# A change to a kernel

A Trainium2 kernel in Tile. Each change is traced through the code before it is run; then its result is given, and at the end why.

## The inputs

From the reference program:

~~~python
D_MODEL = 1024
BATCH = 1
SEQ = 1024
DEPTH = 2
MIX_WIDTH = D_MODEL
ATTN_WIDTH = MIX_WIDTH // 2
POOL_WIDTH = MIX_WIDTH - ATTN_WIDTH
HEAD_DIM = 64
N_HEADS = ATTN_WIDTH // HEAD_DIM
N_KV_HEADS = 2
GROUP = N_HEADS // N_KV_HEADS
KV_WIDTH = N_KV_HEADS * HEAD_DIM
WINDOW = 128
BLOCK = 128
ROT_DIM = HEAD_DIM // 4
ROPE_THETA = 500000.0
POOL_WINDOWS = (2, 4, 8, 16)
N_POOL_GROUPS = len(POOL_WINDOWS)
POOL_GROUP_WIDTH = POOL_WIDTH // N_POOL_GROUPS
IN_WIDTH = ATTN_WIDTH + 2 * KV_WIDTH + POOL_WIDTH
D_FF = ((int(np.ceil(8 * D_MODEL / 3)) + 255) // 256) * 256
N_MOD = 6
EPS = 1e-6
NEG_INF = -1e30
kernel_name = "hybrid_swa_sink_pool_swiglu_block"
_drawn_inputs = setup_inputs
def setup_inputs(seed: int = 0) -> dict:
    key = jax.random.key(seed)
    ks = jax.random.split(key, 20)
    f32 = jnp.float32
    def nrm(k, shape, scale):
        return jax.random.normal(k, shape, f32) * scale
    x = jax.random.normal(ks[0], (BATCH, SEQ, D_MODEL), f32)
    c = jax.random.normal(ks[1], (BATCH, D_MODEL), f32)
    offsets = jax.random.randint(ks[2], (BATCH, 1), 0, 4096, dtype=jnp.int32)
    positions = (offsets + jnp.arange(SEQ, dtype=jnp.int32)[None, :]).astype(jnp.int32)
    return {
        "x": x,
        "c": c,
        "positions": positions,
        "ada_w": nrm(ks[3], (DEPTH, D_MODEL, N_MOD * D_MODEL), D_MODEL ** -0.5),
        "ada_b": nrm(ks[4], (DEPTH, N_MOD * D_MODEL), 0.02),
        "w_in": nrm(ks[5], (DEPTH, D_MODEL, IN_WIDTH), D_MODEL ** -0.5),
        "b_in": nrm(ks[6], (DEPTH, IN_WIDTH), 0.02),
        "sinks": nrm(ks[7], (DEPTH, N_HEADS), 1.0),
        "pool_w": nrm(ks[8], (DEPTH, N_POOL_GROUPS, POOL_GROUP_WIDTH, POOL_GROUP_WIDTH), POOL_GROUP_WIDTH ** -0.5),
        "pool_scale": 1.0 + nrm(ks[9], (DEPTH, POOL_WIDTH), 0.1),
        "w_out": nrm(ks[10], (DEPTH, MIX_WIDTH, D_MODEL), MIX_WIDTH ** -0.5),
        "w_gate": nrm(ks[11], (DEPTH, D_MODEL, D_FF), D_MODEL ** -0.5),
        "w_up": nrm(ks[12], (DEPTH, D_MODEL, D_FF), D_MODEL ** -0.5),
        "w_down": nrm(ks[13], (DEPTH, D_FF, D_MODEL), D_FF ** -0.5),
        "g_pre_mix": 1.0 + nrm(ks[14], (DEPTH, D_MODEL), 0.02),
        "g_post_mix": 1.0 + nrm(ks[15], (DEPTH, D_MODEL), 0.02),
        "g_pre_ffn": 1.0 + nrm(ks[16], (DEPTH, D_MODEL), 0.02),
        "g_post_ffn": 1.0 + nrm(ks[17], (DEPTH, D_MODEL), 0.02),
    }
def setup_inputs(seed=0):
    import zlib
    import numpy as np
    out = dict(_drawn_inputs(seed))
    spreads = {}
    factors = {'b_in': 4.744,
     'sinks': 8.0,
     'g_pre_mix': 4.015,
     'g_post_mix': 3.755,
     'g_pre_ffn': 3.639,
     'g_post_ffn': 4.664}
    for name, (base, spread) in spreads.items():
        noise = np.random.default_rng([zlib.crc32(name.encode()), seed]).standard_normal(out[name].shape)
        drawn = base * np.exp(spread * noise) if base else spread * noise
        out[name] = __import__('jax').numpy.asarray(drawn.astype(out[name].dtype))
    for name, factor in factors.items():
        out[name] = (out[name] * factor).astype(out[name].dtype)
    return out
~~~

## The kernel

This version passes the check below. Parts that the changes do not touch are left out, as marked.

~~~python
import math
from contextlib import ExitStack
import numpy as np
import concourse.bass as bass
import concourse.tile as tile
from concourse import mybir
from concourse.masks import make_identity
from concourse._compat import with_exitstack
F32 = mybir.dt.float32
F32R = mybir.dt.float32r
BF16 = mybir.dt.bfloat16
I32 = mybir.dt.int32
AF = mybir.ActivationFunctionType
ALU = mybir.AluOpType
PSUM = bass.MemoryType.PSUM
DRAM = bass.MemoryType.DRAM
P = 128
S = 1024
D = 1024
DEPTH = 2
NH = 8
NKV = 2
GRP = NH // NKV
HD = 64
ATT = NH * HD
KVW = NKV * HD
QK = ATT + KVW
QKV = ATT + 2 * KVW
POOLW = D - ATT
INW = QKV + POOLW
DFF = 2816
NFF = DFF // P
NPAIR = NFF // 2
KD = D // P
T = 512
NT = T // P
NHALF = S // T
WINDOWS = (2, 4, 8, 16)
HALO = 16
STEP = 12 * T
SW = 192
UW = 576
EPS = 1e-6
THETA = 500000.0
ROT = HD // 4
RH = ROT // 2
NEG = -1e30
SCALE = HD ** -0.5
RSQRT_MAGIC = 1597463007.0
ROUND_MAGIC = 12582912.0
def two_pi_parts():
    parts, rest = [], 2.0 * math.pi
    for _ in range(6):
        step = 2.0 ** (math.floor(math.log2(rest)) - 5)
        part = math.floor(rest / step) * step
        parts.append(part)
        rest -= part
    parts.append(float(np.float32(rest)))
    return parts
@with_exitstack
def hybrid_decoder_kernel(
# ... lines 62 to 77 left out
    g_pre_mix: bass.AP,
    g_post_mix: bass.AP,
    g_pre_ffn: bass.AP,
    g_post_ffn: bass.AP,
    out: bass.AP,
):
    nc = tc.nc
    const = ctx.enter_context(tc.tile_pool(name="const", bufs=1))
    small = ctx.enter_context(tc.tile_pool(name="small", bufs=1))
    sb = ctx.enter_context(tc.tile_pool(name="sb", bufs=1))
    ps = ctx.enter_context(tc.tile_pool(name="ps", bufs=1, space=PSUM))
    dr = ctx.enter_context(tc.tile_pool(name="dr", bufs=1, space=DRAM))
    const.tile([P, 32], F32, name="fill")
    ident_r = const.tile([P, P], F32R, name="ident")
    const.tile([P, 56], F32, name="fill2")
    SMALL = dict(junk=1, st=9, rs=8, ss=4, halo=8, rows=1, cols=2, colp=4, sk=2)
    SHARED = dict(hT=8, fn=4, raw=2, hi=3, lo=3, sa=2, sb=2, ar=2, ada=1, ph=3, G=1)
    REGIONS = dict(
        mix=dict(cfa=2, cfb=2, qkv=5, bqkv=1, uT=4, pt=2, vz=5, qT=1, pth=4, pwh=1, pwl=1),
        up=dict(t2=8, t1=8, t3=8, b22=8, t4=8),
        down=dict(one_b21=1, two_b21=5, one_b12=1, two_b12=5, one_b22=1, two_b22=5, bh=5, bl=2),
    )
    now = {}
    def region(name):
        if "pool" in now:
            now.pop("pool").release()
        if name:
            now.update(name=name, pool=tc.alloc_tile_pool(name=name, bufs=1, reuse_waits="tile"))
    def t_(tag, shape, dt=F32):
        if tag in SMALL:
            return small.tile(shape, dt, tag=tag, name=tag, bufs=SMALL[tag])
        if tag in SHARED:
            return sb.tile(shape, dt, tag=tag, name=tag, bufs=SHARED[tag])
        return now["pool"].tile(shape, dt, tag=tag, name=tag, bufs=REGIONS[now["name"]][tag])
    WIDE = dict(raw=2048, hi=1024, lo=1024)
    def part(tag, n=512):
        tile_, used = now.get(tag, (None, WIDE[tag]))
        if used + n > WIDE[tag]:
            tile_, used = t_(tag, [P, WIDE[tag]], F32 if tag == "raw" else F32R), 0
        now[tag] = (tile_, used + n)
        return tile_[:, used : used + n]
    region("mix")
    def acc_bank():
        return ps.tile([P, 512], F32, tag="acc", name="acc", bufs=4)
    def msc_bank():
        return ps.tile([P, 512], F32, tag="msc", name="msc", bufs=3)
    eye = t_("G", [P, D])[:, :P]
    make_identity(nc, eye)
    NB = S // P
    pos_i = const.tile([P, NB], I32, name="pos_i")
    nc.gpsimd.dma_start(pos_i, positions[0].rearrange("(t p) -> p t", p=P))
    ones_r = const.tile([P, 1], F32R, name="ones_r")
    picks = const.tile([P, 7], F32R, name="picks")
    c_raw = const.tile([P, KD], F32, name="c_raw")
    c_act = const.tile([P, KD], F32, name="c_act")
    ident_made = nc.vector.tensor_copy(ident_r, eye)
    ident = ident_r.bitcast(F32)
    ones = t_("pt", [P, P])
    nc.vector.memset(ones, 1.0)
    nc.vector.tensor_copy(ones_r, ones[:, 0:1])
    ones = ones_r.bitcast(F32)
    pick_row = t_("pth", [P, 7])
    nc.vector.memset(pick_row, 0.0)
    nc.vector.memset(pick_row[:, 3:4], 1.0)
    nc.vector.tensor_copy(picks, pick_row)
    own = const.tile([P, P], F32, name="own")
# ... lines 144 to 146 left out
        fill=0.0, base=0, channel_multiplier=1,
    )
    tpos = const.tile([P, HALO], I32, name="tpos")
    nc.gpsimd.iota(tpos, pattern=[[1, HALO]], base=1, channel_multiplier=0)
    rcnt = const.tile([P, len(WINDOWS), HALO], F32, name="rcnt")
# ... lines 152 to 157 left out
    cos_t = const.tile([P, NB, ROT], F32, name="cos_t")
    sin_t = const.tile([P, NB, ROT], F32, name="sin_t")
    ang = t_("pt", [P, NB, RH])
    turns = t_("pt", [P, NB, RH])
    pos_f = const.tile([P, NB], F32, name="pos_f")
# ... lines 163 to 182 left out
    def rotary_tables(prev):
        for table in (sin_t, cos_t):
            after(nc.scalar.activation(table, table, AF.Sin), prev)
    recent = {}
    def split(hi, lo, src):
        a = nc.scalar.activation(hi, src, AF.Copy)
        v = nc.vector.tensor_sub(lo, src, hi.bitcast(F32))
        for ins, prev in zip((a, v), recent.get("hold", ())):
            after(ins, prev)
        recent["cast"], recent["split"] = a, v
    def weight(*srcs):
        raw = part("raw")
        for psl, view, src in srcs:
            dst = raw[psl]
            if view:
                dst = dst.rearrange("p (a b) -> p a b", a=view)
            nc.sync.dma_start(dst, src)
        hi, lo = part("hi"), part("lo")
        split(hi, lo, raw)
        return hi, lo
    def after(ins, prev):
        tc.add_manual_dep(
            ins.ins, prev.ins.name,
            mybir.DependencyInfo(mybir.DependencyClass.NoSync, mybir.DependencyReason.DATA),
            reason="order on the same engine",
        )
    def one_ahead(makers):
        makers = iter(makers)
        held = [next(makers)()]
        def ask():
            now_ = held.pop()
            for make in makers:
                held.append(make())
                break
            return now_
        return ask
    ALLP = slice(0, P)
    tiles = [slice(t * P, (t + 1) * P) for t in range(NT)]
    issued = [0.0]
    DONE = float("inf")
    def mm(dst, lhs, rhs, start, stop):
        issued[0] += math.prod(dst.shape[1:])
        return nc.tensor.matmul(dst, lhs, rhs, start=start, stop=stop)
    def turn(dst, src, eye_):
        issued[0] += 2 * math.prod(dst.shape[1:])
        return nc.tensor.transpose(dst, src, eye_)
    def mm3(dst, lh, ll, rh, rl, first, last, prev=None):
        ins = mm(dst, lh, rh, first, False)
        if prev is not None:
            after(ins, prev)
        mm(dst, lh, rl, False, False)
        return mm(dst, ll, rh, False, last)
    class Chain:
        def __init__(self, steps, begin=0.0):
            self.steps, self.due = steps, issued[0] + begin * STEP
        def step(self):
            gap = next(self.steps, None)
            self.due = DONE if gap is None else issued[0] + gap * STEP
    class Chains:
        def __init__(self, steps, begin, period):
            self.rest, self.live = list(steps), []
            self.begin, self.period = issued[0] + begin * STEP, period
        @property
        def due(self):
            return min([c.due for c in self.live] + [self.begin if self.rest else DONE])
        def step(self):
            if self.rest and self.due == self.begin:
                self.live.append(Chain(self.rest.pop(0)))
                self.begin = max(self.begin, issued[0]) + self.period * STEP
            else:
                min(self.live, key=lambda c: c.due).step()
                self.live = [c for c in self.live if c.due < DONE]
    def weave(main, *sides):
        for _ in main:
            while sides:
                first = min(sides, key=lambda c: c.due)
                if first.due > issued[0]:
                    break
                first.step()
    def finish_off(*sides):
        while (first := min(sides, key=lambda c: c.due)).due < DONE:
            first.step()
    def rsqrt_mean(ss, n):
        a = t_("rs", [P, 8])[:, :n]
        y = t_("rs", [P, 8])[:, :n]
        z = t_("rs", [P, 8])[:, :n]
        nc.vector.tensor_scalar(a, ss, 1.0 / D, EPS, op0=ALU.mult, op1=ALU.add)
        nc.vector.tensor_scalar(
# ... lines 271 to 278 left out
    def ada_sum(l, n0, got, whole=False):
        src = ada_w[l].rearrange("(p j) n -> p j n", j=KD)
        acc, ws = None, []
        for j in range(0, KD + 2, 2):
            for i, w in enumerate(ws, j - 2):
                if i == 0:
                    acc = t_("ada", [P, 512])
                    ins = nc.vector.tensor_scalar(acc, w, c_act[:, 0:1], None, op0=ALU.mult)
                else:
                    ins = nc.vector.scalar_tensor_tensor(
                        acc, w, c_act[:, i : i + 1], acc, op0=ALU.mult, op1=ALU.add
                    )
                after(ins, recent["split"])
            ws = []
            if j < KD:
                for i in (j, j + 1):
                    w = t_("ar", [P, 512])
                    nc.sync.dma_start(w, src[:, i, n0 : n0 + 512])
                    ws.append(w)
                yield
        if whole:
            got.append(acc)
        else:
            got += [t_("ph", [P, 512], F32R), t_("ph", [P, 512], F32R)]
            split(*got, acc)
        yield
    NROW = 6 * KD + 2 * KD + 4 + 4
    def load_col_rows(l):
        rows = t_("rows", [P, P])[:NROW]
        r = 0
        for src, n in (
            (ada_b[l], 6 * KD), (g_pre_mix[l], KD), (g_pre_ffn[l], KD),
            (pool_scale[l], 4), (b_in[l, QKV:INW], 4),
        ):
            nc.sync.dma_start(rows[r : r + n, :], src.rearrange("(r p) -> r p", p=P))
            r += n
        return rows
    def cols_of(rows):
        bank = msc_bank()
        nc.tensor.transpose(bank[:, :NROW], rows, ident[:NROW, :NROW])
        cols = t_("cols", [P, NROW])
        nc.vector.tensor_copy(cols, bank[:, :NROW])
        return cols
    FIRST_BLOCKS = (
        (0, 1, ("cfa",), 4), (1, 1, ("cfa",), 4), (2, 2, ("cfb",) * 2, 4),
        (4, 2, ("sa", "sa", "sb", "sb"), 2), (6, 2, ("cfa",) * 2, 4),
    )
    def ada_first_load(b):
        k0, nk, tags, step = FIRST_BLOCKS[b]
        cw = nk * P
        src = ada_w[0].rearrange("(p j) n -> p j n", j=KD)
        nj = KD // len(tags)
        ws = []
        for i, tag in enumerate(tags):
            w = t_(tag, [P, nj, 2, cw])
            for j in range(0, nj, step):
                for m, part in enumerate((1, 0)):
                    c0 = part * D + k0 * P
                    nc.sync.dma_start(
                        w[:, j : j + step, m, :], src[:, i * nj + j : i * nj + j + step, c0 : c0 + cw]
                    )
            ws += [w[:, j].rearrange("p m n -> p (m n)") for j in range(nj)]
        return ws
    def ada_first_sum(acc, ws, js):
        for j in js:
            c_ = c_act[:, j : j + 1]
            if j == 0:
                last = nc.vector.tensor_scalar(acc, ws[j], c_, None, op0=ALU.mult)
            else:
                last = nc.vector.scalar_tensor_tensor(acc, ws[j], c_, acc, op0=ALU.mult, op1=ALU.add)
            after(last, recent["summed"])
            recent["summed"] = last
        return last
    def ada_first_row(ws):
        bank = msc_bank()[0:1, : ws[0].shape[1]]
        for j in range(KD):
            nc.tensor.matmul(bank, c_act[:, j : j + 1], ws[j], start=j == 0, stop=j == KD - 1)
        row = t_("ar", [P, 512])[0:1, : ws[0].shape[1]]
        recent["row"] = nc.scalar.activation(row, bank, AF.Copy)
        return row
    def ada_first_ab(b, acc, cols, ab):
        k0, nk = FIRST_BLOCKS[b][:2]
        bank = msc_bank()
# ... lines 362 to 370 left out
        ada_scale(ab, 0, o, cols)
    def ada_scale(ab, sub, o, cols):
        g0 = 6 * KD + sub * KD
        nc.vector.scalar_tensor_tensor(
            ab[:, 0, o], ab[:, 0, o], 1.0, cols[:, g0 + o.start : g0 + o.stop], op0=ALU.add, op1=ALU.mult
        )
    def ada_pair(l, sub, cols, ab):
        held = {}
        def close(r, hi, lo):
# ... lines 380 to 403 left out
        ]
    def ada_columns(l, sub, cols, ab):
        def close(r, acc):
            bank = msc_bank()
            for i in range(4):
                nc.tensor.matmul(
                    bank[:, i : i + 1], acc[:, i * P : (i + 1) * P], ones[:, 0:1], start=True, stop=True
                )
            m, o = r // 2, slice(r % 2 * 4, r % 2 * 4 + 4)
            k0 = (3 * sub + 1 - m) * KD
            nc.vector.tensor_add(ab[:, m, o], bank[:, 0:4], cols[:, k0 + o.start : k0 + o.stop])
            if m == 0:
                ada_scale(ab, sub, o, cols)
# ... lines 417 to 423 left out
    def ada_gate(l, sub):
        gates[l, sub] = row = dr.tile([1, D], F32, tag="gate", name="gate", bufs=2 * DEPTH)
# ... lines 426 to 442 left out
    def load_gate(l, sub):
        G = t_("G", [P, D])
        nc.sync.dma_start(G, gates[l, sub].to_broadcast([P, D]))
        return G
    ADA = KD // 2 + 1
    def ada_flow(jobs, ring, gap):
        ws = [(l, n0, j) for l, n0, _ in jobs for j in range(KD)]
        def load(i):
            if i < len(ws):
                l, n0, j = ws[i]
                src = ada_w[l].rearrange("(p j) n -> p j n", j=KD)
                nc.sync.dma_start(ring[i % len(ring)], src[:, j, n0 : n0 + 512])
# ... lines 455 to 477 left out
    CLOSE = 2.0
    def closing(close, got):
        yield from close(*got) or ()
    def ada_stream(jobs):
        for l, n0, close, *whole in jobs:
            got = []
            yield from ada_sum(l, n0, got, *whole)
            yield from close(*got) or ()
# ... lines 486 to 488 left out
    def square_sum(ss, t, i, src):
        junk = t_("junk", [P, 512], BF16)
        recent["square"] = nc.scalar.activation(
            junk, src, AF.Square, accum_out=ss[:, 2 * t + i : 2 * t + i + 1]
        )
    def inv_rms(ss):
        n = ss.shape[1] // 2
        sm = t_("rs", [P, 8])
        nc.vector.tensor_reduce(
            sm[:, :n], ss.rearrange("p (t i) -> p t i", i=2), axis=mybir.AxisListType.X, op=ALU.add
        )
        return rsqrt_mean(sm[:, :n], n)
    def square_sum_v(ss, t, i, src, junk):
        ins = nc.vector.tensor_tensor_reduce(
            out=junk, in0=src, in1=src, scale=1.0, scalar=0.0, op0=ALU.mult, op1=ALU.add,
            accum_out=ss[:, 2 * t + i : 2 * t + i + 1],
        )
        after(ins, ident_made)
    def stats(xs, ss, ts=range(NT), junk=None):
        for t in ts:
            for i in range(2):
                src = xs[t][:, i * 512 : (i + 1) * 512]
                if junk is not None and i == 0:
                    square_sum_v(ss, t, i, src, junk)
                else:
                    square_sum(ss, t, i, src)
        return inv_rms(ss) if ts[-1] == NT - 1 else None
    def normalise(xs, rstd, into=None, cs=slice(0, D), hold=None):
        xs = [xt[:, cs] for xt in xs]
        into = [xt[:, cs] for xt in into] if into else xs
        for t in range(NT):
            if t % 2 == 0:
                last = ins = nc.vector.tensor_scalar(into[t], xs[t], rstd[:, t : t + 1], None, op0=ALU.mult)
            else:
                recent["scaled"] = ins = nc.scalar.activation(into[t], xs[t], AF.Copy, scale=rstd[:, t : t + 1])
            if hold:
                after(ins, hold[1 - t % 2])
        return last
    def pre_norm_raw(k, ab, prev, xs, hf=None, bank=None):
        if bank is None:
            bank = transposed(k, prev, xs)
        hf = part("raw") if hf is None else hf
        scale, shift = ab[:, 0, k : k + 1], ab[:, 1, k : k + 1]
        nc.scalar.activation(hf, bank, AF.Identity, bias=shift, scale=scale)
        return hf
    def transposed(k, prev, xs):
        src = [xt[:, k * P : (k + 1) * P] for xt in xs]
        bank = msc_bank()
        for t in range(NT):
            ins = turn(bank[:, t * P : (t + 1) * P], src[t], ident)
            if prev is not None:
                after(ins, prev)
        return bank
    def pre_norm_piece(k, ab, prev, xs, keep=None, hf=None, bank=None):
        hf = pre_norm_raw(k, ab, prev, xs, hf, bank)
        if keep is not None:
            nc.sync.dma_start(keep, hf)
        both = t_("hT", [P, 2 * T], F32R)
        hi, lo = both[:, 0:T], both[:, T : 2 * T]
        split(hi, lo, hf)
        return hi, lo
    def wide_tiles(tag):
        xs = []
        for _ in range(NT // 2):
            big = t_(tag, [P, 4, T]).rearrange("p (t i) n -> p t (i n)", t=2)
            xs += [big[:, i, :] for i in range(2)]
        return xs
    def load_residual(h, tag="cfa"):
        xs = wide_tiles(tag)
        for t in range(NT):
            nc.sync.dma_start(xs[t], spill[h][t * P : (t + 1) * P, :])
        return xs
    def post_norm(h, fn, ss, xs):
        rstd = inv_rms(ss)
        yield
        new = dr.tile([T, D], F32, tag=f"x{h}", name=f"x{h}", bufs=2)
# ... lines 565 to 577 left out
    def scaled_add(fn, rstd, G, xt):
        nc.vector.scalar_tensor_tensor(fn, fn, rstd, G, op0=ALU.mult, op1=ALU.mult)
        nc.vector.tensor_add(fn, fn, xt)
    def post_ffn(h, fn, ss, G, into=None):
        rstd = inv_rms(ss)
        new = dr.tile([T, D], F32, tag=f"x{h}", name=f"x{h}", bufs=2)
# ... lines 584 to 597 left out
    def inv_rms_ahead(s0, ahead):
        a, r, y, z = (t_("rs", [P, 8])[:, :1] for _ in range(4))
        nc.vector.scalar_tensor_tensor(a, s0, 1.0 / D, ahead, op0=ALU.mult, op1=ALU.add)
        nc.scalar.activation(r, a, AF.Sqrt)
        nc.vector.reciprocal(y, r)
        nc.vector.scalar_tensor_tensor(z, y, -0.5, a, op0=ALU.mult, op1=ALU.mult)
        nc.vector.tensor_mul(z, z, y)
        nc.vector.scalar_tensor_tensor(y, z, 1.5, y, op0=ALU.add, op1=ALU.mult)
        return y
    def finish(h, t, fn, ss, G, xt=None, ahead=None):
        rstd = inv_rms(ss[:, 2 * t : 2 * t + 2]) if xt is None else inv_rms_ahead(ss[:, 2 * t : 2 * t + 1], ahead)
        rows = slice(t * P, (t + 1) * P)
# ... lines 610 to 620 left out
    def natural_proj(fn, left, wsrc, ss, G, last):
        K = len(left)
# ... lines 623 to 645 left out
    def run(stream, steps=0, *others):
        others = [[o, n, 0] for o, n in others]
        i = 0
        for _ in stream:
            i += 1
            for o in others:
                while o[2] * steps < o[1] * i:
                    o[2] += 1
                    next(o[0], None)
    def drain(stream):
        for _ in stream:
            pass
    halos = {}
    attn = {}
    def kv_rows(l, k):
        return weight(
            (ALLP, 2, w_in[l, k * P : (k + 2) * P, ATT:QKV].rearrange("(a p) n -> p a n", p=P))
        )
    def q_rows(l, k):
        return weight((ALLP, None, w_in[l, k * P : (k + 1) * P, 0:ATT]))
    def u_rows(l, k):
        return weight((ALLP, None, w_in[l, k * P : (k + 1) * P, QKV:INW]))
    def all_rows(rows, l, step=1):
        return [lambda k=k: rows(l, k) for k in range(0, KD, step)]
    def kv_pass(l, hT, par, qkvs, ask, pairs=None, fine=False):
        banks = pairs or [acc_bank() for _ in range(2)]
        dsts = [banks[t // 2][:, t % 2 * 256 : t % 2 * 256 + 256] for t in range(NT)]
# ... lines 673 to 688 left out
        for t in range(NT):
            nc.vector.tensor_add(qkvs[t][:, ATT:QKV], dsts[t], par["bq"][:, ATT:QKV])
    def q_pass(l, hT, par, qkvs, ask, first=None, fine=False):
        banks = [acc_bank() for _ in range(NT)]
        ends = []
# ... lines 694 to 713 left out
        for t in range(NT):
# ... lines 715 to 718 left out
            yield
    def u_pass(l, h, hT, cols, uts, piece_read, ask):
        banks = [acc_bank() for _ in range(4)]
        ends = []
        for k in range(KD):
# ... lines 724 to 727 left out
            for g in range(4):
                sl = slice(g * P, (g + 1) * P)
                ins = mm3(banks[g], wh[:, sl], wl[:, sl], *hT[k], k == 0, False)
                yield
            piece_read(k, ins)
            yield
        for g in range(4):
            sl = slice(g * P, (g + 1) * P)
            for k, wh, wl in ends:
                ins = mm3(banks[g], wh[:, sl], wl[:, sl], *hT[k], False, k == KD - 1)
            ut = t_("uT", [P, UW])[:, : HALO + T]
            c0 = 6 * KD + 2 * KD + 4 + g
            nc.scalar.activation(ut[:, HALO:], banks[g], AF.Identity, bias=cols[:, c0 : c0 + 1])
            if h == 0:
                nc.gpsimd.memset(ut[:, 0:HALO], 0.0)
                halo = t_("halo", [P, HALO])
                nc.gpsimd.tensor_copy(halo, ut[:, T : T + HALO])
                halos[g] = halo
            else:
                nc.gpsimd.tensor_copy(ut[:, 0:HALO], halos[g])
            uts.append(ut)
            yield
        later.extend(lambda k=k: piece_read(k, ins) for k, _, _ in ends)
    def att_rotary(blk, qkv, room):
        rot = qkv[:, 0:QK].rearrange("p (n d) -> p n d", d=HD)
        both = rot[:, :, 0:ROT].rearrange("p n (o d) -> p n o d", o=2)
        nr = NH + NKV
        cb, sbc = (
            tab[:, blk : blk + 1, :].rearrange("p b (o d) -> p b o d", o=2).to_broadcast([P, nr, 2, RH])
            for tab in (cos_t, sin_t)
        )
        tmp = room[:, : 2 * nr * RH].rearrange("p (n o d) -> p n o d", n=nr, o=2)
        nc.vector.tensor_mul(tmp, both[:, :, ::-1, :], sbc)
        nc.vector.tensor_mul(both, both, cb)
        nc.vector.tensor_add(both, both, tmp)
    def att_vals(blk, qkv):
        vh = t_("vz", [P, 3, HD], F32R)
        vl = t_("vz", [P, 3, HD], F32R)
        for v in (vh, vl):
            nc.gpsimd.tensor_copy(v[:, 1, :], picks[:, 0:1].bitcast(F32).to_broadcast([P, HD]))
        vsrc = qkv[:, QK:QKV].rearrange("p (n d) -> p n d", d=HD)
        nc.scalar.activation(vh[:, 0:3:2, :], vsrc, AF.Copy)
        nc.vector.tensor_sub(vl[:, 0:3:2, :], vsrc, vh[:, 0:3:2, :].bitcast(F32))
        attn["v", blk] = (vh, vl)
    def att_keys(blk, qkv):
        stk = part("hi").rearrange("p (n o d) -> p n o d", n=NKV, o=4)
        hi, lo = stk[:, :, 0:4:3, :], stk[:, :, 1:3, :]
        ksrc = qkv[:, ATT:QK].rearrange("p (n o d) -> p n o d", n=NKV, o=1).to_broadcast([P, NKV, 2, HD])
        nc.scalar.activation(hi, ksrc, AF.Copy)
        nc.vector.tensor_sub(lo, ksrc, hi.bitcast(F32))
        return stk
    def att_keys_turned(blk, stk):
        bank = msc_bank()
        for n in range(NKV):
            for o in range(2):
                i = 2 * n + o
                turn(
                    bank[:, i * P : (i + 1) * P].bitcast(F32R),
                    stk[:, n, 2 * o : 2 * o + 2].rearrange("p a d -> p (a d)"), ident_r,
                )
        bv = bank.rearrange("p (n o k) -> p (n o) k", n=NKV, o=2)
        if blk == 0:
            attn["k", 0] = t_("sa", [P, NKV * 2, 2 * P], F32R)
        nc.scalar.activation(attn["k", blk][:, :, P : 2 * P], bv, AF.Copy)
        if blk + 1 < NB:
            nxt = t_("sa", [P, NKV * 2, 2 * P], F32R)
            nc.scalar.activation(nxt[:, :, 0:P], bv, AF.Copy)
            attn["k", blk + 1] = nxt
    def att_queries(n, qkv):
        stk = part("hi").rearrange("p (i o d) -> p i o d", i=GRP, o=2)
        qsrc = qkv[:, n * GRP * HD : (n + 1) * GRP * HD].rearrange("p (i d) -> p i d", d=HD)
        nc.scalar.activation(stk[:, :, 0, :], qsrc, AF.Copy)
        nc.vector.tensor_sub(stk[:, :, 1, :], qsrc, stk[:, :, 0, :].bitcast(F32))
        return stk
    def att_queries_turned(stk):
        bank = msc_bank()
        for i in range(GRP):
            turn(
                bank[:, i * P : (i + 1) * P].bitcast(F32R),
                stk[:, i].rearrange("p a d -> p (a d)"), ident_r,
            )
        qT = t_("qT", [P, GRP * P], F32R)
        nc.scalar.activation(qT, bank, AF.Copy)
        return qT
    def att_seen(blk):
        return slice(0 if blk else P, 2 * P)
    def att_scores(blk, u, qT, kT, S):
        bank = msc_bank()
        cs = att_seen(blk)
        for ii in range(2):
            dst = bank[:, ii * 2 * P : (ii + 1) * 2 * P][:, cs]
            q = qT[:, (2 * u + ii) * P : (2 * u + ii + 1) * P]
            mm(dst, q, kT[0][:, cs], True, False)
            mm(dst, q, kT[1][:, cs], False, True)
        both = bank.rearrange("p (i o k) -> p i o k", i=2, o=2)
        dst = S[:, 2 * u : 2 * u + 2, 0:P]
        if blk:
            nc.scalar.activation(dst, both[:, :, 0, :], AF.Copy)
        else:
            nc.gpsimd.memset(dst, NEG)
        seen = own.bitcast(I32).rearrange("p (o k) -> p o k", o=1).to_broadcast([P, 2, P])
        nc.vector.copy_predicated(dst, seen, both[:, :, 1, :])
    def att_max(S):
        mx = t_("st", [P, 8])[:, :GRP]
        nc.vector.tensor_reduce(mx, S, axis=mybir.AxisListType.X, op=ALU.max)
        nc.vector.tensor_scalar(mx, mx, -SCALE, None, op0=ALU.mult)
        return mx
    def att_softmax(S, nm, on_act):
        sm = t_("st", [P, 8])[:, :GRP]
        es = t_("st", [P, 8])[:, :GRP]
        for i in range(GRP):
            nc.scalar.activation(
                S[:, i, :], S[:, i, :], AF.Exp, bias=nm[:, i : i + 1], scale=SCALE, accum_out=sm[:, i : i + 1]
            )
        nc.vector.reciprocal(es, sm)
        if on_act:
            nc.scalar.activation(S[:, 0, 0:P], S[:, 0, 0:P], AF.Copy, scale=es[:, 0:1])
            nc.scalar.activation(S[:, 1, 0:P], S[:, 1, 0:P], AF.Copy, scale=es[:, 1:2])
        rest = slice(2 if on_act else 0, GRP)
        n = rest.stop - rest.start
        nc.vector.tensor_mul(
            S[:, rest, 0:P], S[:, rest, 0:P],
            es[:, rest].rearrange("p (i o) -> p i o", o=1).to_broadcast([P, n, P]),
        )
    def att_probs(blk, S):
        bank = msc_bank()
        for i in range(GRP):
            turn(bank[:, i * P : (i + 1) * P], S[:, i, 0:P], ident)
        seen = [t_("pth", [P, 512], F32R) for _ in range(2)]
        split(*seen, bank)
        views = [r.rearrange("p (i q) -> p i q", i=GRP) for r in seen]
        if not blk:
            for v in views:
                nc.gpsimd.affine_select(
                    out=v, in_=v, pattern=[[0, GRP], [1, P]], compare_op=ALU.is_ge,
                    fill=0.0, base=0, channel_multiplier=-1,
                )
            return [None, seen]
        here = [t_("pth", [P, 512], F32R) for _ in range(2)]
        for v, r in zip(views, here):
            nc.gpsimd.affine_select(
                out=r.rearrange("p (i q) -> p i q", i=GRP), in_=v, pattern=[[0, GRP], [1, P]],
                compare_op=ALU.is_ge, fill=0.0, base=0, channel_multiplier=-1,
            )
        for v in views:
            nc.gpsimd.affine_select(
                out=v, in_=v, pattern=[[0, GRP], [-1, P]], compare_op=ALU.is_gt,
                fill=0.0, base=0, channel_multiplier=1,
            )
        return [seen, here]
    def att_values(blk, n, probs, cat, t):
        if n == 0:
            attn["pv"] = ps.tile([P, 512], F32, tag="pv", name="pv", bufs=1)
        pv = attn["pv"]
        for ck in (1, 0) if blk else (1,):
            vh, vl = attn["v", blk - 1 + ck]
            vs = slice(n, n + 2)
            opening = n == 0 and ck == 1
            closing = n == NKV - 1 and ck == (0 if blk else 1)
            ins = mm3(
                pv, vh[:, vs].rearrange("p a d -> p (a d)"), vl[:, vs].rearrange("p a d -> p (a d)"),
                *probs[ck], opening, closing, None if opening else attn["open"],
            )
            if opening:
                attn["open"] = ins
        if n == NKV - 1:
            nc.scalar.activation(
                cat[:, :, t * P : (t + 1) * P], pv.rearrange("p (j q) -> p j q", j=GRP), AF.Copy
            )
    ATT_STEPS = NT * NKV * 4 + 3
    def attention(h, qkvs, sink, cat, begin, period):
        def group(t, n):
            blk = h * NT + t
            both = t_("sb", [P, D])
            S = both[:, : GRP * SW].rearrange("p (i k) -> p i k", i=GRP)[:, :, : P + 1]
            room = both[:, GRP * SW :]
            keys = None
            if n == 0:
                if t == 0:
                    att_rotary(blk, qkvs[t], room)
                keys = att_keys(blk, qkvs[t])
            queries = att_queries(n, qkvs[t])
            if n == 0 and t + 1 < NT:
                att_rotary(blk + 1, qkvs[t + 1], room)
            hs = slice(n * GRP, (n + 1) * GRP)
            nc.gpsimd.tensor_copy(S[:, :, P : P + 1], sink[:, hs].rearrange("p (i o) -> p i o", o=1))
            yield LEADS[0]
            if keys is not None:
                att_keys_turned(blk, keys)
            qT = att_queries_turned(queries)
            yield LEADS[1]
            kT = attn["k", blk]
            for u in range(GRP // 2):
                att_scores(blk, u, qT, (kT[:, 2 * n], kT[:, 2 * n + 1]), S)
                if u == 0:
                    yield LEADS[2]
            att_softmax(S, att_max(S), h == 0)
            yield LEADS[3]
            probs = att_probs(blk, S)
            if n == 0:
                att_vals(blk, qkvs[t])
            yield LEADS[4]
            att_values(blk, n, probs, cat, t)
        return Chains([group(t, n) for t in range(NT) for n in range(NKV)], begin, period)
    LEADS = (0.8, 0.8, 0.25, 3.2, 2.2)
    POOL_STEPS = len(WINDOWS) + 1
    def pool_mix(l, h, uts, cols, cat):
        raw = part("raw")
        nc.sync.dma_start(raw.rearrange("p (g d) -> p g d", g=4), pool_w[l].rearrange("g c d -> c g d"))
        pwh, pwl = (t_(tag, [P, 512], F32R) for tag in ("pwh", "pwl"))
        split(pwh, pwl, raw)
        def mapped(g, hi, lo_):
            bank = msc_bank()
            sl = slice(g * P, (g + 1) * P)
            mm3(bank, pwh[:, sl], pwl[:, sl], hi, lo_, True, True)
            sc = cols[:, 8 * KD + g : 8 * KD + g + 1]
            nc.scalar.activation(cat[:, g, :], bank, AF.Copy, scale=sc)
        late = None
        for g, w in enumerate(WINDOWS):
            u = uts[g]
            cur, width = u, 1
            n = HALO + T
            while width < w:
                nxt = t_("pt", [P, UW])[:, : HALO + T]
                lo = 2 * width - 1
                nc.vector.tensor_add(nxt[:, lo:n], cur[:, lo:n], cur[:, lo - width : n - width])
                cur = nxt
                width *= 2
            pooled = t_("pt", [P, UW])[:, : HALO + T][:, :T]
            nc.vector.scalar_tensor_tensor(
                pooled, cur[:, HALO:n], 1.0 / w, u[:, HALO:n], op0=ALU.mult, op1=ALU.subtract
            )
            if h == 0:
                head = pooled[:, 0:HALO]
                nc.vector.tensor_mul(head, cur[:, HALO : 2 * HALO], rcnt[:, g, :])
                nc.vector.tensor_sub(head, head, u[:, HALO : 2 * HALO])
            hi, lo_ = t_("uT", [P, UW], F32R)[:, :T], part("lo")
            split(hi, lo_, pooled)
            if late:
                mapped(*late)
            late = (g, hi, lo_)
            yield 2.0 if h else 3.0
        mapped(*late)
    def mix_out(l, cats, G, last):
        order = [*range(GRP, KD), *range(GRP)]
        left = [cats[k // 4][:, k % 4, :] for k in order]
        def wsrc(i, nh):
            k = order[i]
            cs = slice(nh * 512, (nh + 1) * 512)
            if k < GRP:
                return (
                    (slice(0, HD), None, w_out[l, k * HD : (k + 1) * HD, cs]),
                    (slice(HD, P), None, w_out[l, (GRP + k) * HD : (GRP + k + 1) * HD, cs]),
                )
            return ((ALLP, None, w_out[l, k * P : (k + 1) * P, cs]),)
        fn = [t_("fn", [P, D]) for _ in range(NT)]
        ss = t_("ss", [P, 8])
        return fn, ss, natural_proj(fn, left, wsrc, ss, G, last)
    HK = KD // 2
    B11, B12, B21, B22, T1, T2, T3, T4 = "b11", "b12", "b21", "b22", "t1", "t2", "t3", "t4"
    LEFTS = ("a11", "a12", "a22", "s1", "s2", "s3", "s4")
    def up_right():
        return {
            name: [
                [t_(name, [P, T], F32R) for _ in range(2)] for _ in range(HK)
            ]
            for name in (T2, T1, T3, B22, T4)
        }
# ... lines 996 to 1008 left out
    def double(hi, lo, right):
        banks = [acc_bank() for _ in range(2)]
        for m, bank in enumerate(banks):
            for k in range(HK):
                sl = slice((m * HK + k) * P, (m * HK + k + 1) * P)
                mm3(bank, hi[:, sl], lo[:, sl], *right[k], k == 0, k == HK - 1)
        return banks
    def up_rows(w, l, kh, c0, c1):
        return w[l, kh * HK * P : (kh + 1) * HK * P, c0 * P : c1 * P].rearrange("(a p) n -> p a n", p=P)
    def halves_of(pair):
        return pair[:, 0:512], pair[:, 512:1024]
    def gated(dst, g, u):
        nc.scalar.activation(g, g, AF.Silu)
        nc.vector.tensor_mul(dst, g, u)
    def up_firsts(l, pairs, ops, kept, xs, room=None):
        jobs = [(p, kh) for p in pairs for kh in range(2)]
        def operand(p, kh):
            raw, hi, lo = part("raw", 1024), part("hi", 1024), part("lo", 1024)
            for half, w in zip(halves_of(raw), (w_gate, w_up)):
                nc.sync.dma_start(half.rearrange("p (a b) -> p a b", b=P), up_rows(w, l, kh, 2 * p, 2 * p + 1))
            split(hi, lo, raw)
            return hi, lo
# ... lines 1031 to 1060 left out
    def up_pair(l, p, ops, kept, xs):
# ... lines 1062 to 1068 left out
        X, C, U, E = (t_(tag, [P, D]) for tag in ("fn", "sa", "fn", "sb"))
# ... lines 1070 to 1073 left out
        def times(src, right):
            hi, lo = part("hi", 1024), part("lo", 1024)
            split(*(d.rearrange("p (a b) -> p a b", b=P) for d in (hi, lo)), src)
            return double(hi, lo, ops[right])
        def added(dst, banks, src):
            for m, bank in enumerate(banks):
                nc.vector.tensor_add(halves_of(dst)[m], bank, halves_of(src)[m])
        def keep(name, src):
            nc.sync.dma_start(kept[name][:, p, :], src)
# ... lines 1083 to 1125 left out
    DOWN_GROUPS = [(0, 1)] + [(p, p + 2) for p in range(1, NPAIR, 2)]
    def down_loads(l):
        wd = {name: [] for name in (B11, B21, B12, B22)}
        rows = w_down[l].rearrange("(q o p) n -> o p q n", o=2, p=P)
        def load(name, g):
            odd, dh = int(name[1]) - 1, int(name[2]) - 1
            p0, p1 = DOWN_GROUPS[g]
            tag = "hT" if name == B11 else ("one_" if p1 == 1 else "two_") + name
            w = t_(tag, [P, p1 - p0, 512])
            wd[name].append(w)
            return nc.sync.dma_start(w, rows[odd][:, p0:p1, dh * 512 : (dh + 1) * 512])
        return wd, load
    def left_of(a, p0, p1, c0, c1):
        n, w = p1 - p0, c1 - c0
        raw, lh, ll = (
            part(tag, 2 * w).rearrange("p (i n) -> p i n", n=w)[:, :n, :] for tag in ("raw", "hi", "lo")
        )
        nc.sync.dma_start(raw, a[:, p0:p1, c0:c1])
        split(lh, ll, raw)
        return lh, ll
    def down_prelude(wd, kept):
        left = left_of(kept["a11"], *DOWN_GROUPS[0], 0, T)
        right = t_("ph", [P, 512], F32R), t_("ph", [P, 512], F32R)
        split(*right, wd[B11][0][:, 0, :])
        return left, right
# ... lines 1151 to 1153 left out
        def combine(dst, a, b):
            def sums(g):
                nc.vector.tensor_sub(dst[g], a[g], b[g])
                return dst[g]
            return sums
        def add(dst, a, b):
            nc.vector.tensor_add(dst, a, b)
        def copy(dst, src):
            nc.scalar.activation(dst, src, AF.Copy)
        def e1(t, bank):
            copy(c21[t], bank)
        def e2(t, bank):
            add(c11[t], bank, c21[t])
        def e5(t, bank):
            copy(c22[t], bank)
        def e6(t, bank):
            add(c21[t], bank, c21[t])
            add(c22[t], c22[t], c21[t])
        def e3(t, bank):
            add(c12[t], bank, c22[t])
        def e7(t, bank):
            add(c22[t], bank, c22[t])
            add(c21[t], bank, c21[t])
        def e4(t, bank):
            add(c21[t], bank, c21[t])
# ... lines 1179 to 1245 left out
    state = {}
    def layer_cols(l, rows=None):
        return dict(cols=cols_of(rows or load_col_rows(l)), abm=t_("colp", [P, 2, KD]), abf=t_("colp", [P, 2, KD]))
    def layer_rows(l, d):
        bq = t_("bqkv", [P, QKV])
        eng = nc.sync
        eng.dma_start(bq, b_in[l : l + 1, 0:QKV].to_broadcast([P, QKV]))
        sk = t_("sk", [P, NH])
        eng.dma_start(sk, sinks[l : l + 1, :].to_broadcast([P, NH]))
        nc.vector.tensor_scalar(sk, sk, 1.0 / SCALE, None, op0=ALU.mult)
        d["bq"], d["sink"] = bq, sk
# ... lines 1257 to 1261 left out
    pv = ps.tile([P, 512], F32, tag="pv", name="pv", bufs=1)
    par = layer_cols(0, rows0)
    acc = ada_first_row(wss[0])
    rotary_angles()
    rstd = stats(xs, t_("rs", [P, 8]), junk=t_("pth", [P, 512]))
    FIRST_COLS = (slice(0, P), slice(P, 2 * P), slice(2 * P, D))
# ... lines 1268 to 1271 left out
    def first_pieces(b):
        k0, nk = FIRST_BLOCKS[b][:2]
        bank = transposed(k0, None, xs)
        ada_first_ab(b, acc, par["cols"], par["abm"])
        for k in range(k0, k0 + nk):
            hf = t_("uT", [P, UW])[:, :T]
            hts[0].append(pre_norm_piece(k, par["abm"], None, xs, None, hf, bank))
            bank = None
    wss.append(ada_first_load(1))
    first_pieces(0)
    acc = ada_first_row(wss[1])
# ... lines 1283 to 1285 left out
    def second_piece():
        first_pieces(1)
        rest.extend((recent["cast"], recent["split"]))
# ... lines 1289 to 1324 left out
    FIRST = (3, NPAIR - 3)
    for l in range(DEPTH):
        cols = par["cols"]
        if l:
            layer_rows(l, par)
        pieces = {}
        def piece_read(k, ins):
            pieces[k] = pre_norm_piece(k, par["abm"], ins, xs1)
        qkvs = {h: [] for h in range(NHALF)}
        uts = {h: [] for h in range(NHALF)}
        cats = {}
        qkvs[0] = [t_("qkv", [P, QKV]) for _ in range(NT)] if l else qkvs0
        def dense0():
            yield from q_pass(l, hts[0], par, qkvs[0], ask) if l else queries0
            yield from kv_pass(l, hts[0], par, qkvs[0], ask) if l else keys0
# ... lines 1340 to 1346 left out
        qkvs[1] = [t_("qkv", [P, QKV]) for _ in range(NT)]
        by_hand = tc.manual_schedule(engines={mybir.EngineType.PE})
        by_hand.__enter__()
        def gate_flow():
            one, two = ada_gate(l, 0)
            yield from ada_flow([one], [cats[0][1][:, i, :] for i in range(4)], 1.8)
            while 1 not in cats:
                yield 0.5
            yield from ada_flow([two], [cats[1][1][:, i, :] for i in range(4)], 1.8)
        gate = Chain(gate_flow())
        att = attention(0, qkvs[0], par["sink"], cats[0][0], 0.5, 3.8)
        def dense():
            yield from u_pass(l, 0, hts[0], cols, uts[0], piece_read, ask)
            pool.due = issued[0] + 1.5 * STEP
            cats[1] = (t_("cfb", [P, 4, T]), t_("cfb", [P, 4, T]))
            yield from q_pass(l, pieces, par, qkvs[1], ask, None, True)
            yield from kv_pass(l, pieces, par, qkvs[1], ask, None, True)
# ... lines 1364 to 1366 left out
        G = load_gate(l, 0)
        fn, ss, out0 = mix_out(l, cats[0], G, att)
# ... lines 1369 to 1375 left out
        kept0 = dr.tile([KD, P, T], F32, tag="h0", name="h0", bufs=DEPTH)
        hts0 = []
        def first_half():
            for _ in post_norm(0, fn, ss, res0):
                yield 0.5
            while pair.due < DONE:
                yield 0.5
            yield 2.5
            for k in range(KD):
                hts0.append(pre_norm_piece(k, par["abf"], None, fn, kept0[k]))
                yield 0.5
        ops = {}
        kept = {
            n: dr.tile([P, NPAIR, 512], F32, tag=f"keep{n}", name=f"keep{n}", bufs=DEPTH) for n in LEFTS
        }
        firsts_x = dr.tile([sum(FIRST), P, 1024], F32, tag="firsts", name="firsts", bufs=DEPTH)
# ... lines 1392 to 1416 left out
        fn, ss, out1 = mix_out(l, cats[1], G, att)
# ... lines 1418 to 1420 left out
        def second_norm():
            yield from post_norm(1, fn, ss, xs)
            region("up")
            ops.update(up_right())
            for k in range(HK):
                f0, f1 = (
                    pre_norm_raw(kk, par["abf"], None, fn, part_)
                    for kk, part_ in zip((k, k + HK), halves_of(t_("sa", [P, 2 * T])))
                )
                up_sums(k, f0, f1, kept0, ops)
                yield
# ... lines 1432 to 1440 left out
        def ups():
            for p in range(NPAIR):
                for i, _ in enumerate(up_pair(l, p, ops, kept, firsts_x if p < sum(FIRST) else None)):
                    g = p - (NPAIR - len(DOWN_GROUPS))
                    if g >= 0 and i == 1:
                        after(load(B11, g), recent["raw"])
                    yield
        run(ups(), 5 * NPAIR + 2 * (NPAIR - sum(FIRST)), (side, 2 * ADA + 4))
        drain(side)
        G = load_gate(l, 1)
# ... lines 1451 to 1453 left out
        fn = [[t_(tag, [P, D]) for _ in range(NT)] for tag in ("fn",)]
        fn.append([t_(tag, [P, D]) for tag in ("sa", "sa", "sb", "sb")])
        ss = [t_("ss", [P, 8]) for _ in range(NHALF)]
# ... lines 1457 to 1498 left out
            xs1 = wide_tiles("cfb")
# ... lines 1500 to 1502 left out
_INS = [
# ... lines 1504 to 1506 left out
_OUTS = [((1, S, D), "float32")]
def build(arrays):
    import concourse.bacc as _bacc
    nc = _bacc.Bacc("TRN2", target_bir_lowering=False, num_devices=1)
    args = []
    for name in _INS:
        a = arrays[f"in_{name}_dram"]
        args.append(
            nc.dram_tensor(f"in_{name}_dram", a.shape, mybir.dt.from_np(a.dtype), kind="ExternalInput").ap()
        )
    for i, (shape, dtype) in enumerate(_OUTS):
        dt = mybir.dt.from_np(np.dtype(dtype))
        args.append(nc.dram_tensor(f"out_{i}_dram", shape, dt, kind="ExternalOutput").ap())
    with tile.TileContext(nc) as tc:
        hybrid_decoder_kernel(tc, *args)
    return nc
def kernel(**inputs):
    from concourse.bass_utils import run_bass_kernel_spmd as _run
    arrays = {f"in_{name}_dram": np.ascontiguousarray(inputs[name]) for name in _INS}
    nc = build(arrays)
    r = _run(nc, [arrays], core_ids=[0])
    return r.results[0]["out_0_dram"]
~~~

## The check

Each version is built for the chip and then run in the instruction-level simulator with its race detector on. The run must end, and the outputs must be finite and agree with the reference within bounds. A version can fail by a data race, a semaphore race, a deadlock, NaN or inf, wrong values, a read of memory that it has not written, or a refusal by the build. The simulator fills memory that was never written with NaN and refuses most reads of bytes that still belong to an earlier tile. Tile gives a tile its slot at its first write; tiles of one tag take their slots in the order in which the code first writes them, while other ready work may be reordered; a deadlock over slots is found when the kernel is built. The race detector takes semaphore waits and drains, with what follows from them, as order. Queue order serves between TensorE's matmuls and transposes, except in the row-tile case below; on another engine it does not order a compute instruction's write after an earlier compute instruction's read, whatever the distance. It also counts as data races, when nothing orders them, two engines on one PSUM bank and 32-partition quadrant, reads included; two matmuls from different row tiles of one tiling mode into one bank and quadrant; and two Pool instructions in which different Q7 cores both read or both write the same 16 partitions, the cores being counted from each operand's start partition. A wait on an engine's compute instruction covers its earlier compute instructions. Most reads of SBUF or PSUM bytes last written under another tensor's name are refused, padding included.

## Change 1, to the kernel above

~~~diff
--- before.py
+++ after.py
@@ -90,10 +90,10 @@
     const.tile([P, 32], F32, name="fill")
     ident_r = const.tile([P, P], F32R, name="ident")
     const.tile([P, 56], F32, name="fill2")
-    SMALL = dict(junk=1, st=9, rs=8, ss=4, halo=8, rows=1, cols=2, colp=4, sk=2)
+    SMALL = dict(junk=1, st=9, rs=8, ss=4, halo=4, cols=2, colp=4, sk=2)
     SHARED = dict(hT=8, fn=4, raw=2, hi=3, lo=3, sa=2, sb=2, ar=2, ada=1, ph=3, G=1)
     REGIONS = dict(
-        mix=dict(cfa=2, cfb=2, qkv=5, bqkv=1, uT=4, pt=2, vz=5, qT=1, pth=4, pwh=1, pwl=1),
+        mix=dict(cfa=2, cfb=2, qkv=5, bqkv=1, uT=4, pt=2, vz=4, dz=2, qT=1, pth=4, pwh=1, pwl=1),
         up=dict(t2=8, t1=8, t3=8, b22=8, t4=8),
         down=dict(one_b21=1, two_b21=5, one_b12=1, two_b12=5, one_b22=1, two_b22=5, bh=5, bl=2),
     )
@@ -304,7 +304,7 @@
         yield
     NROW = 6 * KD + 2 * KD + 4 + 4
     def load_col_rows(l):
-        rows = t_("rows", [P, P])[:NROW]
+        rows = t_("ar", [P, 512])[:NROW, :P]
         r = 0
         for src, n in (
             (ada_b[l], 6 * KD), (g_pre_mix[l], KD), (g_pre_ffn[l], KD),
@@ -760,15 +760,15 @@
         nc.vector.tensor_mul(tmp, both[:, :, ::-1, :], sbc)
         nc.vector.tensor_mul(both, both, cb)
         nc.vector.tensor_add(both, both, tmp)
-    def att_vals(blk, qkv):
-        vh = t_("vz", [P, 3, HD], F32R)
-        vl = t_("vz", [P, 3, HD], F32R)
+    def att_vals(tag, src):
+        vh = t_(tag, [P, 3, HD], F32R)
+        vl = t_(tag, [P, 3, HD], F32R)
         for v in (vh, vl):
             nc.gpsimd.tensor_copy(v[:, 1, :], picks[:, 0:1].bitcast(F32).to_broadcast([P, HD]))
-        vsrc = qkv[:, QK:QKV].rearrange("p (n d) -> p n d", d=HD)
+        vsrc = src.rearrange("p (n d) -> p n d", d=HD)
         nc.scalar.activation(vh[:, 0:3:2, :], vsrc, AF.Copy)
         nc.vector.tensor_sub(vl[:, 0:3:2, :], vsrc, vh[:, 0:3:2, :].bitcast(F32))
-        attn["v", blk] = (vh, vl)
+        return vh, vl
     def att_keys(blk, qkv):
         stk = part("hi").rearrange("p (n o d) -> p n o d", n=NKV, o=4)
         hi, lo = stk[:, :, 0:4:3, :], stk[:, :, 1:3, :]
@@ -855,42 +855,24 @@
             turn(bank[:, i * P : (i + 1) * P], S[:, i, 0:P], ident)
         seen = [t_("pth", [P, 512], F32R) for _ in range(2)]
         split(*seen, bank)
-        views = [r.rearrange("p (i q) -> p i q", i=GRP) for r in seen]
         if not blk:
-            for v in views:
-                nc.gpsimd.affine_select(
-                    out=v, in_=v, pattern=[[0, GRP], [1, P]], compare_op=ALU.is_ge,
-                    fill=0.0, base=0, channel_multiplier=-1,
-                )
-            return [None, seen]
+            return [seen]
         here = [t_("pth", [P, 512], F32R) for _ in range(2)]
-        for v, r in zip(views, here):
+        for v, r in zip(seen, here):
             nc.gpsimd.affine_select(
-                out=r.rearrange("p (i q) -> p i q", i=GRP), in_=v, pattern=[[0, GRP], [1, P]],
-                compare_op=ALU.is_ge, fill=0.0, base=0, channel_multiplier=-1,
-            )
-        for v in views:
-            nc.gpsimd.affine_select(
-                out=v, in_=v, pattern=[[0, GRP], [-1, P]], compare_op=ALU.is_gt,
-                fill=0.0, base=0, channel_multiplier=1,
+                out=r.rearrange("p (i q) -> p i q", i=GRP), in_=v.rearrange("p (i q) -> p i q", i=GRP),
+                pattern=[[0, GRP], [1, P]], compare_op=ALU.is_ge, fill=0.0, base=0, channel_multiplier=-1,
             )
         return [seen, here]
-    def att_values(blk, n, probs, cat, t):
-        if n == 0:
+    def att_values(n, vals, probs, opening, closing, cat, t):
+        if opening:
             attn["pv"] = ps.tile([P, 512], F32, tag="pv", name="pv", bufs=1)
         pv = attn["pv"]
-        for ck in (1, 0) if blk else (1,):
-            vh, vl = attn["v", blk - 1 + ck]
-            vs = slice(n, n + 2)
-            opening = n == 0 and ck == 1
-            closing = n == NKV - 1 and ck == (0 if blk else 1)
-            ins = mm3(
-                pv, vh[:, vs].rearrange("p a d -> p (a d)"), vl[:, vs].rearrange("p a d -> p (a d)"),
-                *probs[ck], opening, closing, None if opening else attn["open"],
-            )
-            if opening:
-                attn["open"] = ins
-        if n == NKV - 1:
+        vh, vl = (v[:, n : n + 2].rearrange("p a d -> p (a d)") for v in vals)
+        ins = mm3(pv, vh, vl, *probs, opening, closing, None if opening else attn["open"])
+        if opening:
+            attn["open"] = ins
+        if closing:
             nc.scalar.activation(
                 cat[:, :, t * P : (t + 1) * P], pv.rearrange("p (j q) -> p j q", j=GRP), AF.Copy
             )
@@ -900,15 +882,19 @@
             blk = h * NT + t
             both = t_("sb", [P, D])
             S = both[:, : GRP * SW].rearrange("p (i k) -> p i k", i=GRP)[:, :, : P + 1]
-            room = both[:, GRP * SW :]
+            step = both[:, GRP * SW : GRP * SW + KVW]
             keys = None
             if n == 0:
                 if t == 0:
-                    att_rotary(blk, qkvs[t], room)
+                    att_rotary(blk, qkvs[t], both)
                 keys = att_keys(blk, qkvs[t])
             queries = att_queries(n, qkvs[t])
             if n == 0 and t + 1 < NT:
-                att_rotary(blk + 1, qkvs[t + 1], room)
+                att_rotary(blk + 1, qkvs[t + 1], both)
+            if n == 0:
+                if blk:
+                    nc.gpsimd.tensor_sub(step, qkvs[t][:, QK:QKV], attn["raw"])
+                attn["raw"] = qkvs[t][:, QK:QKV]
             hs = slice(n * GRP, (n + 1) * GRP)
             nc.gpsimd.tensor_copy(S[:, :, P : P + 1], sink[:, hs].rearrange("p (i o) -> p i o", o=1))
             yield LEADS[0]
@@ -925,11 +911,16 @@
             yield LEADS[3]
             probs = att_probs(blk, S)
             if n == 0:
-                att_vals(blk, qkvs[t])
-            yield LEADS[4]
-            att_values(blk, n, probs, cat, t)
+                if blk:
+                    attn["vals", blk] = [attn["v"], att_vals("dz", step)]
+                attn["v"] = att_vals("vz", qkvs[t][:, QK:QKV])
+                attn["vals", blk] = attn.get(("vals", blk)) or [attn["v"]]
+            parts = list(zip(attn["vals", blk], probs))
+            for i, (vals, prob) in enumerate(parts):
+                yield LEADS[4 + i]
+                att_values(n, vals, prob, n + i == 0, n == NKV - 1 and i == len(parts) - 1, cat, t)
         return Chains([group(t, n) for t in range(NT) for n in range(NKV)], begin, period)
-    LEADS = (0.8, 0.8, 0.25, 3.2, 2.2)
+    LEADS = (0.8, 0.8, 0.25, 3.2, 1.2, 0.8)
     POOL_STEPS = len(WINDOWS) + 1
     def pool_mix(l, h, uts, cols, cat):
         raw = part("raw")
~~~

### Trace

**1. The hunks.**
- `SMALL`: tag `rows` is dropped and `halo` goes from 8 to 4. `mix`: `vz` goes from 5 to 4 and a new tag `dz=2` is added.
- `load_col_rows`: the rows live in an `ar` tile `[P, 512]`, view `[:NROW, :P]`.
- `att_vals(tag, src)`: returns the pair and no longer stores `attn["v", blk]`.
- `att_probs`: the affine_selects on `seen` are gone, and block 0 returns `[seen]`.
- `att_values`: one mm3 per call, on PSUM tag `pv`.
- `group`: rotary scratch is at the start of `both`, `step` is columns 768..895, and a Pool `tensor_sub` and `attn["raw"]` are new.
- `group` end: `attn["v"]`, `attn["vals", blk]`, and a loop over parts.
- `LEADS`: six entries.

**2. Space.** Bytes per partition: `rows` −512, halo −4·64 = −256, `vz` −768, `dz` +2·768 = +1536. Net 0, so size is no question.

**3. Does `halo=4` suffice?** In layer 0, h=0 makes four tiles and h=1 reads them in `nc.gpsimd.tensor_copy(ut[:, 0:HALO], halos[g])`. Layer 1 makes four more only after those reads in code order, so tile g takes slot g after its read.

**4. Rows in `ar`.** NROW = 48+16+4+4 = 72. The DMAs cover 8·6+8+8+4+4 = 72 rows of 128 columns, and `cols_of` reads exactly that range. The tag has two slots, shared with `ada_first_row` and `ada_sum`. In the startup code `layer_cols(0, rows0)` stands before `ada_first_row(wss[0])`, so the rows are read before that row is written. The layer-1 call site is in omitted lines and is left open.

**5. Is the new sum the same arithmetic?** Column k of S holds the current block's score where k ≤ q and the previous block's otherwise (`copy_predicated` under `own`). The old code computed strict-mask·v_prev + mask·v_cur. The new code pairs `seen` (unmasked) with v_prev and `here` (k ≤ q) with v_cur − v_prev, which gives v_cur where k ≤ q and v_prev elsewhere. The `zip` order is [previous, dz] against [seen, here], which matches. In block 0, k > q holds NEG, whose exponential is 0, so the missing mask costs nothing.

**6. `both` and `step`.** Rotary scratch is 2·10·8 = 160 columns at the start of `both`. S uses columns up to 768, written later, and Tile tracks the overlap. `step` at 768..895 lies clear of both. The Pool `tensor_sub` reads and writes SBUF only, fp32, with all operands starting at partition 0, which is legal. It fills `step` before `att_vals("dz", step)` reads it in the same group. Rotary changes columns below QK only, so V is intact.

**7. Is `attn["raw"]` still held?** Block 4 reads `qkvs[0][3]`. There are five `qkv` slots: A0..A3 then B0, after which B1, B2, B3 replace A0, A1, A2. A3 is untouched until layer 1. A2 is released by the subtract opening group 6, due near 0.5+6·3.8 = 23.3 steps. B3 is written after the h=1 `q_pass`, following at least 16 steps of dense work plus side work. That subtract is on Pool and needs the `both` slot of group 4, whose transposes are due near 20.75. No cycle appears in the printed lines.

**8. `pv`.** Opening is n=0, i=0, with `start` over all 512 columns. Closing is n=1 on the last part. Group offsets: part 0 at 6.25, part 1 at 7.05. The next group's part 0 is 3.8 after this one's, so accumulations do not cross. The slice `v[:, n:n+2]` gives [v0, 0] or [0, v1], with zeros from `picks`. Start and stop flags agree.

**9. `vz` with four slots, first trips of layer 0.** Block 0 makes pair V0 (slots 0,1) and `attn["v"]` = V0. `attn.get(("vals", 0))` is None, so `attn["vals", 0]` = [V0]. Block 1: `attn["vals", 1]` = [V0, dz1], then V1 takes slots 2,3. Block 2: [V1, dz2], then V2 needs two free slots: 0,1 on V0's release, or V1's. V0's apparent last reader is part 0 of group (block 1, n=1), at 3·3.8+6.25 = 17.65. V2's write is due at 4·3.8+5.05 = 20.25. Within the layer this closes, and `dz` likewise: part 1 at 18.45 precedes 20.25.

**10. Is `attn` fresh in layer 1?** The dictionary is created once by `attn = {}`, outside `for l in range(DEPTH)`, with DEPTH = 2. For blk > 0, `attn["vals", blk] = [attn["v"], att_vals("dz", step)]` overwrites the entry before the `or` line. For blk = 0 nothing overwrites it. In layer 1, block 0:
- `attn["v"] = att_vals("vz", ...)` makes a new pair W0;
- `attn.get(("vals", 0)) or [attn["v"]]` returns layer 0's non-empty list [V0].

W0 is therefore not used by block 0, and `vh, vl = (... for v in vals)` feeds layer 0's V0 to the matmuls for n=0 and n=1. The old code avoided this, since `attn["v", blk] = (vh, vl)` was overwritten every layer. No printed line clears the dictionary. Whether an omitted one does cannot be seen.

**11. How does the stale reference show itself?** Tile's release of a tile depends on all its accessors. V0's accessors now include layer 1's block-0 matmuls. V2 of layer 0 shares four slots with V0 and V1, so its first write waits for V0's release, unless V1's slots come free first. That release waits for a layer-1 matmul, whose operands come from layer 1's input, hence from layer 0's attention output, including block 3 and therefore V2. If they do not, the cycle is V2's write → V0's release → layer-1 block-0 matmul → layer-0 block-3 output → V2's write. Moreover `region("up")` releases the `mix` pool, whose space the up tiles need while V0 is still held. Both are waits over slots, found at build.

**12. Alternatives.** Were the release fixed earlier than the late reader, the matmuls would read bytes now under other names, which would be G. A builder check on a tile of a released pool would be H. The release rule over all accessors favours the cycle. Wrong values would need V0's bytes to survive into layer 1, and that hold is what closes the cycle.

**13. Weighing.** The arithmetic, the `pv` flags, `step`, the `qkv` lifetime and the space all close. The stale `attn["vals", 0]` in layer 1 does not, and no schedule avoids it. The forecast is a slot deadlock found while building, with a stale-tile read as the second possibility.

Verdict before the run: it deadlocks (chance of passing: 4 in 100).

### Result

The version deadlocked.

~~~text
DeadlockException: Deadlock detected!
Tile ar_4376 (needed by I-4378, InstDMACopy from kernel.py::990) is waiting for a slot of tag 'ar' (without tag= or offset=, a tile's tag is its name) of pool 'sb' (bufs=2); all of that tag's slots are held by ar_4301, ar_4302.
Tile fn_4713 (needed by I-4717, InstDMACopy from kernel.py::1062) is waiting for a slot of tag 'fn' (without tag= or offset=, a tile's tag is its name) of pool 'sb' (bufs=4); all of that tag's slots are held by fn_3505, fn_3506, fn_3507, fn_3508.
Tile sa_4440 (needed by I-4446, InstActivation from kernel.py::532) is waiting for a slot of tag 'sa' (without tag= or offset=, a tile's tag is its name) of pool 'sb' (bufs=2); all of that tag's slots are held by sa_4288, sa_4363.
Tile raw_4708 (needed by I-4711, InstDMACopy from kernel.py::1056) is waiting for a slot of tag 'raw' (without tag= or offset=, a tile's tag is its name) of pool 'sb' (bufs=2); all of that tag's slots are held by raw_4588, raw_4707.
Tile acc_4526 (needed by I-4528, InstMatmult from kernel.py::225) is waiting for a slot of tag 'acc' (without tag= or offset=, a tile's tag is its name) of pool 'ps' (bufs=4); all of that tag's slots are held by acc_4420, acc_4421, acc_4489, acc_4490.
Tile msc_4538 (needed by I-4539, InstMatmult from kernel.py::228) is waiting for a slot of tag 'msc' (without tag= or offset=, a tile's tag is its name) of pool 'ps' (bufs=3); all of that tag's slots are held by msc_4441, msc_4447, msc_4532.
Tile hi_4626 (needed by I-4630, InstActivation from kernel.py::188) is waiting for a slot of tag 'hi' (without tag= or offset=, a tile's tag is its name) of pool 'sb' (bufs=3); all of that tag's slots are held by hi_4483, hi_4520, hi_4589.
If the tiles on a line above must be live at the same time, raise bufs= for their tag or give some of them another tag.
  line 1517, in kernel: nc = build(arrays)
  line 1511, in build: with tile.TileContext(nc) as tc:
~~~

## Trying a fix

Step 10 found the stale `attn["vals", 0]`, and step 11's `region("up")` branch fits. `sa_4440` (kernel.py::532, `pre_norm_raw`) and likely `ar_4376` stall downstream of `up` tiles awaiting V0's layer-1 reader. No line names `vz`. Block 0 needs a fresh list every layer.

~~~diff
--- before.py
+++ after.py
@@ -915,5 +915,6 @@
                     attn["vals", blk] = [attn["v"], att_vals("dz", step)]
                 attn["v"] = att_vals("vz", qkvs[t][:, QK:QKV])
-                attn["vals", blk] = attn.get(("vals", blk)) or [attn["v"]]
+                if not blk:
+                    attn["vals", blk] = [attn["v"]]
             parts = list(zip(attn["vals", blk], probs))
             for i, (vals, prob) in enumerate(parts):
~~~

Block 0 of each layer now reads the pair just written, so no layer-1 matmul keeps a layer-0 `mix` tile alive and the `up` tiles can take its bytes. Blocks above 0 keep their two-part list, and space is unchanged. The stuck tiles show layer 0's attention already past its slots. The remaining risk is layer 1: `rows` in `ar` at an unprinted call, or a race or value error that the build stop hid. Chance of passing: 77 in 100.

The patched version passed the check.

The run confirms that storing block 0's list anew in each layer removes the deadlock, and that layer 1, with `rows` in `ar`, raises no fault in the check; the patched version was not run on a chip. The patch cures the fault and gives up no part of the change. That the stuck tiles "show" layer 0's attention past its slots remains an inference: the `ar` reading and the link to the `up` tiles rest on left-out lines.

## Why change 1 failed

The rule is that a tile is held until the last of all its accessors, and a tile placed over its bytes waits for them. The readers counted are those that the code names, so a stale dictionary entry lengthens the hold as surely as an intended one.

Before the change `attn["v", blk] = (vh, vl)` stored a fresh pair under each key in every layer, which protected block 0 although `attn` outlives the loop.

On a chip. The build stops while the instructions are being ordered, so no program exists and nothing reaches a chip.

The trace in hindsight. The forecast was right, and step 10 decided it: block 0 keeps the old list. The pass, with only that storing line patched, settles that no left-out line had cleared the dictionary, the doubt left there. Step 11 puts the first wait at the third block's `vz` write. The message shows no `vz` tile waiting, and its `sa` line points past layer 0's attention, so the up-region wait that step 11 adds second is the likelier place; neither is shown outright. The conclusions of steps 3 to 9 are supported by the pass, including the layer-1 call of `load_col_rows` left open in step 4. The alternatives in step 12 were not met.

To carry over. When a change caches tiles in a dictionary made outside the layer loop, run the second layer by hand for each key. A `get(...) or` that finds the first layer's entry extends that tile's life across the slot and pool reuse between them.
